# A change to a kernel

A Trainium2 kernel in Tile. Each change is traced through the code before it is run; then its result is given, and at the end why.

## The inputs

From the reference program:

~~~python
D_MODEL = 1024
BATCH = 1
SEQ = 256
DEPTH = 2
N_EVEN = (DEPTH + 1) // 2
N_ODD = DEPTH // 2
DN_ALPHA = (2.0 * DEPTH) ** 0.25
DN_BETA = (8.0 * DEPTH) ** -0.25
LN_EPS = 1e-5
NEG = -1e30
Q_BLOCK = 128
GM_WIDTH = D_MODEL // 2
GM_GROUPS = 4
GM_GROUP_DIM = GM_WIDTH // GM_GROUPS
GM_CHUNK = 128
MLA_HEADS = 8
MLA_NOPE = 64
MLA_ROPE = 32
MLA_V = 64
MLA_Q_RANK = D_MODEL // 4
MLA_KV_RANK = D_MODEL // 8
ROPE_BASE = 10000.0
AB_IN = 2 * GM_WIDTH + MLA_Q_RANK + MLA_KV_RANK + MLA_ROPE
AB_MIX = GM_WIDTH + MLA_HEADS * MLA_V
AB_SPLITS = (GM_WIDTH, 2 * GM_WIDTH, 2 * GM_WIDTH + MLA_Q_RANK,
             2 * GM_WIDTH + MLA_Q_RANK + MLA_KV_RANK)
NSA_HEADS = 16
NSA_GROUPS = 2
NSA_HPG = NSA_HEADS // NSA_GROUPS
NSA_DH = 64
NSA_CMP_LEN = 32
NSA_CMP_STRIDE = 16
NSA_CMP_HIDDEN = 256
NSA_SEL_LEN = 64
NSA_TOPK = 8
NSA_SEL_QBLOCK = 64
NSA_WINDOW = 512
NSA_BRANCHES = 3
NSA_KV = NSA_GROUPS * NSA_DH
C_MIX = NSA_HEADS * NSA_DH
NSA_FORCE = 1e4
MOE_GROUPS = 4
TOP_K = 2
def setup_inputs(seed=0):
    out = dict(first_inputs(seed))
    for name, value in second_inputs(seed + 1).items():
        if name != "x":
            out[name + "_2"] = value
    return out
def setup_inputs(seed=0):
    import zlib
    import numpy as np
    out = dict(_drawn_inputs(seed))
    spreads = {}
    factors = {'ab_gm_ln_b': 3.218,
     'ab_mla_q_norm': 4.335,
     'c_gate_b': 2.726,
     'mlstm_b_i_2': 45.608,
     'mlstm_norm_w_2': 3.019,
     'norm_xattn_w_2': 8.0,
     'norm_mem_w_2': 3.113,
     'norm_final_w_2': 8.411}
    for name, (base, spread) in spreads.items():
        noise = np.random.default_rng([zlib.crc32(name.encode()), seed]).standard_normal(out[name].shape)
        drawn = base * np.exp(spread * noise) if base else spread * noise
        out[name] = __import__('jax').numpy.asarray(drawn.astype(out[name].dtype))
    for name, factor in factors.items():
        out[name] = (out[name] * factor).astype(out[name].dtype)
    return out
~~~

## The kernel

This version passes the check below. Parts that the changes do not touch are left out, as marked.

~~~python
import itertools
import math
from contextlib import ExitStack, contextmanager
import numpy as np
import concourse.bass as bass
import concourse.tile as tile
from concourse import mybir
F32 = mybir.dt.float32
F32R = mybir.dt.float32r
BF = mybir.dt.bfloat16
I32 = mybir.dt.int32
U32 = mybir.dt.uint32
# ... lines 13 to 16 left out
D = 1024
# ... lines 18 to 120 left out
def _prepare(inp):
# ... lines 122 to 160 left out
    def units(gate, up, down):
        n, u = gate.shape[0], gate.shape[2] // 256
# ... lines 163 to 171 left out
    def ff(x):
        return x.reshape((-1,) + x.shape[-2:])
# ... lines 174 to 226 left out
class Builder:
    def __init__(self, tc, ctx, aps, out):
        self.tc, self.nc, self.a, self.out = tc, tc.nc, aps, out
        nc = self.nc
        self.const = ctx.enter_context(tc.tile_pool(name="const", bufs=1))
        self.state = ctx.enter_context(tc.tile_pool(name="state", bufs=1))
        self.ring = ctx.enter_context(tc.tile_pool(name="ring", bufs=RING))
        self.psum = ctx.enter_context(tc.tile_pool(name="ps", bufs=8, space=bass.MemoryType.PSUM))
        self.row = ctx.enter_context(tc.tile_pool(name="row", bufs=3))
        self.tmp = ctx.enter_context(tc.tile_pool(name="tmp", bufs=2))
# ... lines 237 to 243 left out
        first = [("ab_in", 0, k0, ks, 416) for k0, ks in _slots(D, 416)]
        self.early[first[0]] = self.load(*first[0])
        nc.sync.dma_start(self.x[:, 1, :], aps["x"][128:256, :])
        for f in first[1:]:
# ... lines 248 to 250 left out
        self.identb = self.const.tile([128, 128], BF, name="identb")
        nc.vector.tensor_copy(self.identb, self.ident)
        self.identr = self.const.tile([128, 128], F32R, name="identr")
        nc.vector.tensor_copy(self.identr, self.ident)
        self.mnegb = self.const.tile([128, 128], BF, name="mnegb")
        nc.vector.tensor_copy(self.mnegb, self.c("mneg"))
        self.trib = self.const.tile([128, 128], BF, name="trib")
        nc.vector.tensor_tensor(self.trib, self.c("low"), self.ident, op=OP.subtract)
        self.onesb = self.const.tile([128, 128], BF, name="onesb")
# ... lines 260 to 272 left out
    def bank(self, *shape, dt=F32):
        n = 1
        for d in shape:
            n *= d
        t = self.psum.tile([128, 512], F32, name="ps")
        v = t[:, :n]
        if len(shape) == 2:
            v = v.rearrange("p (a b) -> p a b", a=shape[0])
        elif len(shape) == 3:
            v = v.rearrange("p (a b c) -> p a b c", a=shape[0], b=shape[1])
        return v
# ... lines 284 to 290 left out
    def copy(self, dst, src, scale=1.0):
        self.flip ^= 1
        if self.flip:
            return self.nc.scalar.activation(dst, src, AF.Copy, scale=scale)
# ... lines 295 to 297 left out
    def copy_act(self, dst, src):
        return self.nc.scalar.activation(dst, src, AF.Copy)
    def split(self, h, l, src):
        return [self.nc.scalar.activation(h, src, AF.Copy),
                self.nc.vector.tensor_tensor(l, src, h.bitcast(F32), op=OP.subtract)]
    def rsqrt(self, v, shape, name="rs"):
        nc = self.nc
        y = self.tmp.tile([128] + shape, F32, name=name)
        t = self.tmp.tile([128] + shape, F32, name=name + "t")
        nc.vector.tensor_scalar(y.bitcast(I32), v.bitcast(I32), -0.5, 1597463007.0,
                                op0=OP.mult, op1=OP.add)
        for _ in range(3):
# ... lines 310 to 313 left out
    def rsqrt1(self, v, name):
        nc = self.nc
        y = self.tmp.tile([128, 1], F32, name=name)
        t = self.tmp.tile([128, 1], F32, name=name + "t")
# ... lines 318 to 340 left out
    def load_split(self, name, b, ks0=None, after=None):
        K, blocks = DENSE[name]
        nb = blocks[b]
        for k0, ks in _slots(K, nb):
            if ks0 not in (None, k0):
                continue
            w = self.load(name, b, k0, ks, nb)
            for p0 in range(0, ks, 2):
                n = min(2, ks - p0)
                h = self.spl.tile([128, 1024], F32R, name="wh")[:, :n * nb].rearrange(
                    "p (k n) -> p k n", k=n)
                lo = self.spl.tile([128, 1024], F32R, name="wl")[:, :n * nb].rearrange(
                    "p (k n) -> p k n", k=n)
                with self.behind(after and after(k0 + p0)):
                    self.split(h, lo, w[:, p0:p0 + n, :])
                for k in range(n):
                    yield k0 + p0 + k, h[:, k, :], lo[:, k, :]
    def mm3(self, ps, xt, k, t, wh, wl, first, last):
        mm = self.nc.tensor.matmul
        xh, xl = xt
        mm(ps, xh[:, k, t], wh, start=first, stop=False)
        mm(ps, xh[:, k, t], wl, start=False, stop=False)
        mm(ps, xl[:, k, t], wh, start=False, stop=last)
    def dense_a(self, xt, name, b):
        K, blocks = DENSE[name]
        nb, kt = blocks[b], K // 128
        ps = [self.bank(nb) for _ in range(2)]
        for k, wh, wl in self.load_split(name, b):
            for i in range(2):
                self.mm3(ps[i], xt, k, slice(i * 128, (i + 1) * 128), wh, wl, k == 0, k == kt - 1)
        return ps
    def dense_t(self, xt, name, b, ready):
        K, blocks = DENSE[name]
        nb, kt = blocks[b], K // 128
        after = ready(0)
        ws = list(self.load_split(name, b, after=lambda k: after[0] if k < FIRST else after[1]))
        for i in range(2):
            if i:
                ready(i)
            ps = self.bank(nb)
            for k, wh, wl in ws:
                self.mm3(ps, xt, k, slice(i * 128, (i + 1) * 128), wh, wl, k == 0, k == kt - 1)
            yield i, ps
    def dense_b(self, xt, name, b):
        xh, xl = xt
        K, blocks = DENSE[name]
        nb, kt = blocks[b], K // 128
        nch = nb // 128
        ps = [self.bank(2, 256) for _ in range(-(-nch // 2))]
        mm = self.nc.tensor.matmul
        for k, wh, wl in self.load_split(name, b):
            for c in range(nch):
                o = ps[c // 2][:, c % 2, :]
                f = slice(c * 128, (c + 1) * 128)
                mm(o, wh[:, f], xh[:, k, :], start=(k == 0 and c % 2 == 0), stop=False,
                   skip_group_check=True)
                mm(o, wh[:, f], xl[:, k, :], start=False, stop=False, skip_group_check=True)
                mm(o, wl[:, f], xh[:, k, :], start=False, stop=(k == kt - 1), skip_group_check=True)
            yield
        return [ps[c // 2][:, c % 2, :] for c in range(nch)]
    @contextmanager
    def behind(self, ins):
        with ExitStack() as st:
            for i in ins or ():
                st.enter_context(self.tc.issue_after(i.ins))
            yield
    def new_xt(self):
        return (self.state.tile([128, 8, 256], F32R, name="xth"),
                self.state.tile([128, 8, 256], F32R, name="xtl"))
    def transpose_in(self, xt, i, k0, src, copy=None):
        h, lo = xt
        out = []
        t = slice(i * 128, (i + 1) * 128)
        kt = src.shape[1] // 128
        for k in range(0, kt, 4):
            n = min(4, kt - k)
            ps = self.bank(n, 128)
            for a in range(n):
                self.nc.tensor.transpose(ps[:, a, :], src[:, (k + a) * 128:(k + a + 1) * 128], self.ident)
            d = slice(k0 + k, k0 + k + n)
            if lo is None:
                out.append((copy or self.copy)(h[:, d, t], ps))
# ... lines 423 to 428 stand in the diff
        nh = -(-n // 512)
        st = self.tmp.tile([128, 2, 2, 6], F32, name="st")
        mv = self.tmp.tile([128, 2, 2], F32, name="mv")
        v = self.tmp.tile([128, 2], F32, name="var")
        for i in range(2):
            for h in range(nh):
                nc.vector.bn_stats(st[:, i, h, :], r[:, i, h * 512:min(n, (h + 1) * 512)])
            nc.vector.bn_aggr(mv[:, i, :], st[:, i, :nh, :])
        return mv, v
    def stats(self, r, i, b):
        if b == 0 and i == 0:
            self.st = self.tmp.tile([128, 2, 2, 6], F32, name="st")
# ... lines 441 to 457 stand in the diff
            c = slice(h * 512, (h + 1) * 512)
            nc.vector.scalar_tensor_tensor(src[:, i, c], src[:, i, c], mv[:, 0:1], g[:, c],
                                           op0=OP.subtract, op1=OP.mult)
        for h in range(2):
            c = slice(h * 512, (h + 1) * 512)
            last = nc.vector.scalar_tensor_tensor(self.x[:, i, c], src[:, i, c], rs, b[:, c],
                                                  op0=OP.mult, op1=OP.add)
        if i == 1:
            self.pending = None
        return [last]
# ... lines 468 to 474 stand in the diff
        for i in range(2):
            self.ln_tile(i)
    def squares(self, src, i, b, junk):
        if b == 0 and i == 0:
            self.ss = self.tmp.tile([128, 2, 2], F32, name="ss")
        self.nc.scalar.activation(junk, src[:, i, b * 512:(b + 1) * 512], AF.Square,
                                  accum_out=self.ss[:, i, b:b + 1])
    def rms_tile(self, dst, src, i, w):
        nc = self.nc
        v = self.tmp.tile([128, 1], F32, name=f"var{i}")
        nc.vector.tensor_tensor(v, self.ss[:, i, 0:1], self.ss[:, i, 1:2], op=OP.add)
        nc.vector.tensor_scalar(v, v, 2.0 ** 26 / D, 2.0 ** 26 * 1e-6, op0=OP.mult, op1=OP.add)
        rs = self.rsqrt1(v, f"rs{i}")
        for h in range(2):
            c = slice(h * 512, (h + 1) * 512)
            last = nc.vector.scalar_tensor_tensor(dst[:, c], src[:, c], rs, w[:, c], op0=OP.mult,
                                                  op1=OP.mult)
        return last
    def rms_into(self, xt, dst, w):
# ... lines 494 to 500 stand in the diff
            done.append(self.rms_tile(dst[i], self.x[:, i, :], i, w))
            last = self.transpose_in(xt, i, 0, dst[i])
            return first, [last[-1]]
        return ready
    def causal_mask(self, out, n=1):
        rhs = self.mnegb if n == 1 else self.mnegb[:, None, :].to_broadcast([128, n, 128])
        self.nc.tensor.matmul(out, self.identb, rhs, start=False, stop=True, skip_group_check=True)
    def softmax(self, ps, nb, pool, rsum, bufs):
        nc = self.nc
        n = ps.shape[2]
        m = pool.tile([128, 4], F32, name="smax", bufs=4)
        nc.vector.tensor_reduce(m[:, :nb], ps, axis=AX.X, op=OP.max, negate=True)
        p = pool.tile([128, 512], F32, name="sp", bufs=bufs)[:, :nb * n]
        for j in range(nb):
            nc.scalar.activation(p[:, j * n:(j + 1) * n], ps[:, j, :], AF.Exp, bias=m[:, j:j + 1],
                                 accum_out=rsum[:, j:j + 1])
        return p
    def attend(self, jobs, pool, bufs):
        live = []
        for n in range(len(jobs) + 2):
            if n < len(jobs):
                scores, sums, _ = jobs[n]
                live.append([self.softmax(ps, ps.shape[1], pool, r, bufs)
                             for ps, r in zip(scores(), sums)])
                yield
            if 1 <= n <= len(jobs):
                live[n - 1] = [self.p_transposed(p, pool, bufs) for p in live[n - 1]]
                yield
            if n >= 2:
                for b, pt in enumerate(live[n - 2]):
                    jobs[n - 2][2](b, pt)
                yield
    @staticmethod
    def run(gen):
        while True:
            try:
                next(gen)
            except StopIteration as e:
                return e.value
    @staticmethod
    def turns(*gens):
        gens = list(gens)
        while gens:
            for g in list(gens):
                for _ in range(g[1]):
                    try:
                        next(g[0])
                    except StopIteration:
                        gens.remove(g)
                        break
                    yield
    def p_transposed(self, p, pool, bufs):
        m = p.shape[1] // 128
        ps = self.bank(m, 128)
        for j in range(m):
            self.nc.tensor.transpose(ps[:, j, :], p[:, j * 128:(j + 1) * 128], self.ident)
        pt = pool.tile([128, 512], F32, name="pt", bufs=bufs)[:, :m * 128].rearrange(
            "p (a b) -> p a b", a=m)
        self.copy(pt, ps)
        return pt
    def moments(self, norm, i, b, junk):
        if norm == "ln":
            self.stats(self.x, i, b)
        else:
            self.squares(self.x, i, b, junk)
    def residual_part(self, xt, name, k0, scale):
        for b in range(2):
            ps = [self.bank(512) for _ in range(2)]
            n = 0
            for k, wh, wl in self.load_split(name, b, k0):
                for i in range(2):
                    self.mm3(ps[i], xt, k, slice(i * 128, (i + 1) * 128), wh, wl, n == 0, n == 3)
                n += 1
                yield
            for i in range(2):
                x = self.x[:, i, b * 512:(b + 1) * 512]
                self.nc.vector.scalar_tensor_tensor(x, x, scale, ps[i], op0=OP.mult, op1=OP.add)
    def residual_last(self, xt, name, k0, norm, ready):
        ws = [list(self.load_split(name, b, k0)) for b in range(2)]
        for i in range(2):
# ... lines 581 to 589 left out
    def ab_mixer(self):
        nc, tc = self.nc, self.tc
        mm, tr = nc.tensor.matmul, nc.tensor.transpose
        with tc.tile_pool(name="ab", bufs=1) as wk, \
                tc.tile_pool(name="abs", bufs=SPLIT) as self.spl:
# ... lines 595 to 627 left out
            for i, ps in self.dense_t(xt, "ab_in", 0,
                                      lambda i: (self.transpose_in(xt, i, 0, self.x[:, i, :])[:0],) * 2):
                nc.scalar.activation(cc[:, i, :], ps, AF.Copy)
# ... lines 631 to 688 left out
            cb = cos[:, :, None, :].to_broadcast([128, 2, 9, 16])
            sb = sin[:, :, None, :].to_broadcast([128, 2, 9, 16])
# ... lines 691 to 696 left out
            for i in range(2):
                nc.vector.tensor_copy(kk[:, i, :, 64:96],
                                      q[:, i, 8:9, 64:96].to_broadcast([128, 8, 32]))
            mv, var = self.layer_norm(v, None, None)
            nc.vector.tensor_scalar(var, mv[:, :, 1], 1e-5, None, op0=OP.add)
            rs = self.rsqrt(var, [2])
            ws = wk.tile([128, 4, 128], F32, name="ws")
            nc.gpsimd.tensor_tensor(ws, self.s("gm_ws").rearrange("p (g t) -> p g t", g=4),
                                    self.c("low")[:, None, :].to_broadcast([128, 4, 128]), op=OP.mult)
            for i in range(2):
                nc.vector.scalar_tensor_tensor(v[:, i, :], v[:, i, :], mv[:, i, 0:1], gg,
# ... lines 708 to 720 left out
            o = [self.bank(8, 64) for _ in range(2)]
# ... lines 722 to 758 left out
            def ready(i):
                nc.vector.reciprocal(rsum[i], rsum[i])
                nc.vector.tensor_tensor(yb[:, i, :].rearrange("p (h d) -> p h d", h=8), o[i],
                                        rsum[i][:, :, None].to_broadcast([128, 8, 64]), op=OP.mult)
# ... lines 763 to 765 left out
    def nsa_mixer(self):
        nc, tc = self.nc, self.tc
        mm, tr = nc.tensor.matmul, nc.tensor.transpose
        with tc.tile_pool(name="nsa", bufs=1) as wk, \
                tc.tile_pool(name="nsas", bufs=SPLIT) as self.spl:
# ... lines 771 to 773 left out
            def ready(i):
                last = ln(i)
                last = last, self.transpose_in(xt, i, 0, self.x[:, i, :])[-1:]
                return last
# ... lines 778 to 785 left out
            for c in range(2):
# ... lines 787 to 796 left out
                nc.vector.tensor_tensor(
                    b[:, :, :, 0:15], win,
                    self.s("cpos", c * 16, 16)[:, :, None, None].to_broadcast([128, 16, 2, 15]), op=OP.add)
# ... lines 800 to 816 left out
            def compress():
# ... lines 818 to 845 left out
                for g in range(2):
                    ps = self.bank(64)
                    rep = wk.tile([128, 2, 8, 16], F32, name="rep", bufs=2)
                    nc.vector.tensor_copy(rep, hT[:, :, 1, g:g + 1, :].to_broadcast([128, 2, 8, 16]))
# ... lines 850 to 853 left out
                    nc.vector.tensor_tensor(vb, ps[:, None, :].to_broadcast([128, 8, 64]),
                                            self.c("bd")[:, :, None].to_broadcast([128, 8, 64]),
# ... lines 856 to 859 left out
            def compressed(g):
# ... lines 861 to 874 left out
                nc.vector.tensor_tensor(sc, ps, cn[:, :, None, :].to_broadcast([128, 2, 8, 16]), op=OP.add)
                mx = wk.tile([128, 2, 8], F32, name="mx", bufs=2)
                mb = mx[:, :, :, None].to_broadcast([128, 2, 8, 16])
# ... lines 878 to 884 left out
                nc.vector.tensor_tensor(sc, sc, cv[:, :, None, :].to_broadcast([128, 2, 8, 16]), op=OP.mult)
# ... lines 886 to 904 left out
            def job(g, i, h):
                nk = (i + 1) * 128
                m = 2 - i
                def scores():
                    while g not in asked:
                        next(aside)
                    if h == 0:
                        obs[g, i] = [self.bank(8, 64) for _ in range(2)]
                    pss = [self.bank(2 * m, nk) for _ in range(2)]
# ... lines 914 to 935 left out
            def merge(g, i):
# ... lines 937 to 939 left out
                for br in range(2):
# ... lines 941 to 944 left out
                    cb = cf[:, :, None].to_broadcast([128, 8, 64])
# ... lines 946 to 1001 left out
        ps = self.bank(3, n)
# ... lines 1003 to 1012 left out
    def rounds(self, wk, mxc, first):
# ... lines 1014 to 1016 left out
        nc.vector.tensor_scalar(c[:, 0:1], mxc, float(first) + 0.5, None, op0=OP.is_ge)
        nc.vector.tensor_scalar(c[:, 1:2], mxc, float(first) + 128.5, None, op0=OP.is_ge)
# ... lines 1019 to 1021 left out
    def overflow(self, ri, srcs, pm, wgt, acc, n, first, nunits, fetch, norm):
# ... lines 1023 to 1025 left out
        with tc.If(nr > 0):
            with tc.tile_pool(name="ovf", bufs=1) as wk:
                fst = wk.tile([128, 1], F32, name="fst")
                cur = wk.tile([128, 1], F32, name="cur")
                nc.vector.memset(fst, float(first))
                with tc.For_i(0, nr, 1):
                    nc.vector.memset(cur, 0.0)
                    with tc.For_i(0, n, 1) as e:
# ... lines 1034 to 1038 left out
                        eb = eq[:, None, :].to_broadcast([128, 2, n])
# ... lines 1040 to 1067 left out
                        yp = [self.bank(512) for _ in range(2)]
# ... lines 1069 to 1127 left out
    def mem_kv(self, l, pool):
# ... lines 1129 to 1134 left out
        ss = self.tmp.tile([128, 2], F32, name="ss")
        v = self.tmp.tile([128, 2], F32, name="var")
# ... lines 1137 to 1141 left out
        for i in range(2):
            nc.scalar.activation(me[i], me[i], AF.Copy, scale=rs[:, i:i + 1])
        for k in range(0, 8, 2):
            ps = self.bank(2, 256)
            for a in range(2):
# ... lines 1147 to 1149 left out
                nc.scalar.activation(mT[:, k + a, :], ps[:, a, :], AF.Copy,
# ... lines 1151 to 1153 left out
        ps = [self.bank(2, 256) for _ in range(2)]
# ... lines 1155 to 1162 left out
        for c in range(2):
            nc.scalar.activation(kv[:, c * 512:(c + 1) * 512], ps[c].rearrange("p a t -> p (a t)"),
                                 AF.Copy)
# ... lines 1166 to 1168 left out
        for i in range(2):
# ... lines 1170 to 1173 left out
            nc.scalar.activation(kv[:, i * 512:(i + 1) * 512], ps, AF.Copy)
        nc.gpsimd.dma_start(out[:, 1, :], kv)
    @staticmethod
    def pump(gen, n):
        for _ in range(n):
            next(gen, None)
    def moe1(self, l):
# ... lines 1181 to 1183 left out
        with tc.tile_pool(name=f"m1r{l}", bufs=1) as rk:
            with tc.tile_pool(name=f"m1{l}", bufs=1) as wk, \
                    tc.tile_pool(name=f"m1w{l}", bufs=EXTRA) as self.extra:
# ... lines 1187 to 1191 left out
                sel = wk.tile([128, 2, 32], BF, name="sel")
                wgt = rk.tile([128, 2, 32], F32, name="wgt")
                for i in range(2):
                    self.ln_tile(i)
                    xT = wk.tile([128, 8, 128], F32, name="xg", bufs=2)
                    last = self.transpose_in((xT, None), 0, 0, x[:, i, :], self.copy_act)
# ... lines 1198 to 1207 left out
                    nc.vector.tensor_tensor(le.rearrange("p (g e) -> p g e", g=4),
                                            lg[:, i, 8:40].rearrange("p (g e) -> p g e", g=4),
                                            pen[:, :, None].to_broadcast([128, 4, 8]), op=OP.add)
# ... lines 1211 to 1220 left out
                with self.behind(last):
# ... lines 1222 to 1224 left out
                mxc, _ = self.positions(wk, sel, 32, pm)
                def gather(n):
                    G = wk.tile([128, 2, 4, 32], F32R, name="G", bufs=2)
                    for i in range(2):
                        nc.vector.tensor_tensor(
                            G[:, i], self.c("iota", 0, 32)[:, None, :].to_broadcast([128, 4, 32]),
                            pm[:, i, n * 4:(n + 1) * 4, None].to_broadcast([128, 4, 32]),
# ... lines 1232 to 1259 left out
                for n in range(8):
# ... lines 1261 to 1284 left out
                    yp = [self.bank(512) for _ in range(2)]
# ... lines 1286 to 1314 left out
    def hybrid(self, l):
        nc, tc = self.nc, self.tc
        mm, tr = nc.tensor.matmul, nc.tensor.transpose
        with tc.tile_pool(name=f"hy{l}", bufs=1) as wk:
# ... lines 1319 to 1339 left out
            nc.vector.tensor_tensor_scan(F, self.c("ones").to_broadcast([128, 256]), ab, 0.0, op0=OP.mult, op1=OP.add)
# ... lines 1341 to 1351 left out
            nc.scalar.activation(Fh, F, AF.Copy, scale=-1.0)
# ... lines 1353 to 1359 left out
            for c in range(4):
                nc.scalar.activation(pad[:, c, 3:259], ps[c], AF.Copy)
# ... lines 1362 to 1403 left out
            def mlstm():
                for hp in range(2):
                    pm = self.bank(2, 256)
                    for a in range(2):
                        h = 2 * hp + a
                        mm(pm[:, a, :], self.ident[64:68, 64 + h:65 + h].to_broadcast([4, 128]), M, start=True,
                           stop=True)
                    pss = [self.bank(384) for _ in range(2)]
# ... lines 1412 to 1436 left out
                    nc.scalar.activation(hm[:, :, 2 * hp:2 * hp + 2, :], ps, AF.Copy)
                    yield
            def mlstm_norm():
# ... lines 1440 to 1446 left out
                def by_head(t):
                    return t[:, :, :, None].to_broadcast([128, 2, 4, 64])
# ... lines 1449 to 1456 left out
                nc.vector.tensor_tensor(h2f, h2f, mnr[:, None, :].to_broadcast([128, 2, 256]), op=OP.mult)
                nc.vector.tensor_tensor(cat[:, :, 0:256], h2f, so, op=OP.mult)
            def conv_norm():
                ct = wk.tile([128, 2, 256], F32, name="sg")
                for i in range(2):
# ... lines 1462 to 1464 left out
                    nc.scalar.activation(ct[:, i, :], ps, AF.Copy)
                mv, var = self.layer_norm(ct, None, None)
                nc.vector.tensor_scalar(var, mv[:, :, 1], 1e-6, None, op0=OP.add)
                rs = self.rsqrt(var, [2])
                for i in range(2):
                    nc.vector.scalar_tensor_tensor(ct[:, i, :], ct[:, i, :], mv[:, i, 0:1], clw,
# ... lines 1471 to 1475 left out
            def job(i, c):
                nk = (i + 1) * 128
                def scores():
                    if c == 0:
                        obs[i] = self.bank(8, 64)
                    pss = [self.bank(2, nk) for _ in range(2)]
# ... lines 1482 to 1486 left out
                    for a in range(2):
                        for b in range(2):
                            h = 2 * (c + b) + a
                            for f in (Fh, Fl):
                                mm(pss[a][:, b, :], self.identr[:, 64 + h:65 + h].to_broadcast([128, 128]),
# ... lines 1492 to 1494 left out
                def values(a, pt):
# ... lines 1496 to 1500 left out
                    if (c, a) == (2, 1):
                        nc.vector.reciprocal(rsum[i], rsum[i])
                        nc.vector.tensor_tensor(
                            cat[:, i, 512:1024].rearrange("p (c a d) -> p a c d", c=4, a=2),
                            obs[i].rearrange("p (c a) d -> p a c d", a=2),
                            rsum[i][:, :, :, None].to_broadcast([128, 2, 4, 64]), op=OP.mult)
# ... lines 1507 to 1519 left out
    def xattn(self, l):
        nc, tc = self.nc, self.tc
        mm, tr = nc.tensor.matmul, nc.tensor.transpose
        with tc.tile_pool(name=f"xa{l}", bufs=1) as wk:
# ... lines 1524 to 1535 left out
            def job(i, h):
# ... lines 1537 to 1544 left out
                def values(b, pt):
# ... lines 1546 to 1549 left out
                    if h == 2:
                        nc.vector.reciprocal(rsum[i], rsum[i])
                        nc.vector.tensor_tensor(o2[:, i, :].rearrange("p (h d) -> p h d", h=4), obs[i],
                                                rsum[i][:, :, None].to_broadcast([128, 4, 128]),
# ... lines 1554 to 1573 left out
    def swiglu_units(self, units, wk, ready=None):
        nc = self.nc
        mm, tr = nc.tensor.matmul, nc.tensor.transpose
        def down(un, w, hT):
            _, _, _, nt, y, first, last, _, after = un
            ws = self.split_slot(w)
            steps = [(x, i) for x in ws for i in range(nt)]
            if last:
                steps.sort(key=lambda v: v[1])
            for n, ((ch, wh, wl), i) in enumerate(steps):
                c, nn = divmod(ch, 2)
                self.mm3(y()[i][nn], hT, c, slice(i * 128, (i + 1) * 128), wh, wl, first and c == 0,
                         last and c == 1)
                if last and n % 4 == 3:
                    after(i)
        prev = None
        for un in units:
            table, idx, xt, nt, y, first, last, ahead, after = un
# ... lines 1592 to 1594 left out
            gu = [self.bank(512) for _ in range(nt)]
# ... lines 1596 to 1623 left out
    def ffn(self):
        nc, tc = self.nc, self.tc
        with tc.tile_pool(name="ffn", bufs=1) as wk:
            nrm = [wk.tile([128, D], F32, name="nrm", bufs=2) for _ in range(2)]
            xt = self.new_xt()
            y = [[self.bank(512) for _ in range(2)] for _ in range(2)]
# ... lines 1630 to 1637 left out
    def moe2(self):
# ... lines 1639 to 1641 left out
        with tc.tile_pool(name="m2r", bufs=1) as rk:
            with tc.tile_pool(name="m2", bufs=1) as wk:
# ... lines 1644 to 1647 left out
                sel = wk.tile([128, 2, 8], BF, name="sel")
                wgt = rk.tile([128, 2, 8], F32, name="wgt")
                for i in range(2):
                    self.rms_tile(hx[i], x[:, i, :], i, nw)
                    xT = wk.tile([128, 8, 128], F32, name="xgh", bufs=2)
                    last = self.transpose_in((xT, None), 0, 0, hx[i], self.copy_act)
# ... lines 1654 to 1660 left out
                with self.behind(last):
# ... lines 1662 to 1665 left out
                marks = [placed, last[-1]]
                ri = self.rounds(rk, mxc, 128)
                st, yb = {}, {}
                def prep(e):
# ... lines 1670 to 1675 left out
                    for src, dst in zip((xh, xl), xg):
                        for k in range(0, 8, 4):
# ... lines 1678 to 1682 left out
                            nc.scalar.activation(dst[:, k:k + 4, :], ps, AF.Copy)
# ... lines 1684 to 1690 left out
                    nc.scalar.activation(St, ps, AF.Copy)
# ... lines 1692 to 1694 left out
                    ws = wk.tile([128, 1], F32, name="ws", bufs=2)
                    nc.vector.tensor_copy(ws, ps)
                    st[e] += [St, ws]
                def start(e):
                    yb[e] = [[self.bank(512) for _ in range(2)]]
                def finish(e):
                    _, St, ws = st.pop(e)
                    yp, = yb.pop(e)
                    yh = wk.tile([128, D], F32R, name="yh", bufs=1)
                    yl = wk.tile([128, D], F32R, name="yl", bufs=1)
                    for nn in range(2):
                        nf = slice(nn * 512, (nn + 1) * 512)
                        nc.scalar.activation(yh[:, nf], yp[nn], AF.Copy, scale=ws)
                        nc.vector.scalar_tensor_tensor(yl[:, nf], yp[nn], ws, yh[:, nf].bitcast(F32),
                                                       op0=OP.mult, op1=OP.subtract)
                    yield
                    for i in range(2):
                        for nn in range(2):
                            nf = slice(nn * 512, (nn + 1) * 512)
                            ps = self.bank(512)
                            mm(ps, St[:, i * 128:(i + 1) * 128], yh[:, nf], start=True, stop=False)
                            mm(ps, St[:, i * 128:(i + 1) * 128], yl[:, nf], start=False, stop=True)
                            nc.vector.tensor_tensor(x[:, i, nf], x[:, i, nf], ps, op=OP.add)
                            if e == 7:
                                self.moments("rms", i, nn, ps)
                coming, going = [prep(0)], []
                def ahead(e, u):
                    if u == 0:
                        start(e)
                    if u == 1 and coming:
                        self.run(coming.pop())
                    if u == 1 and going:
                        self.run(going.pop())
                    if u == 2 and e < 7:
                        coming.append(prep(e + 1))
                    if u > 3 and coming:
                        next(coming[0], None)
                def after(e):
                    g = finish(e)
                    if e < 7:
                        next(g)
                        going.append(g)
                    else:
                        self.run(g)
                self.pump(coming[0], 5)
                self.swiglu_units(
                    [("wm2", e * 11 + u, (lambda e=e: st[e][0]), 1, (lambda e=e: yb[e]), u == 0, u == 10,
                      (lambda e=e, u=u: ahead(e, u)), (lambda i, e=e: after(e)))
                     for e in range(8) for u in range(11)], wk, lambda i: (marks, marks))
            def fetch(w, e, u):
                for s in range(3):
                    nc.gpsimd.dma_start(w[:, 4 * s:4 * s + 4, :], self.a["wm2"][
                        bass.ds(e * 11 + u, 1), s].rearrange("o p (a f) -> (o p) a f", a=4))
                return lambda c, nn: 2 * c + nn
            self.overflow(ri, [xh.bitcast(F32), xl.bitcast(F32)], pm, wgt, x, 8, 128, 11, fetch, "rms")
    def final(self):
        nc, tc = self.nc, self.tc
        with tc.tile_pool(name="fin", bufs=1) as wk:
            r = wk.tile([128, 2, D], F32, name="r")
            w = self.rows("nfin")
            for i in range(2):
                self.rms_tile(r[:, i, :], self.x[:, i, :], i, w)
                nc.sync.dma_start(self.out[i * 128:(i + 1) * 128, :], r[:, i, :])
    def store_x(self):
        for i in range(2):
            self.nc.sync.dma_start(self.out[i * 128:(i + 1) * 128, :], self.x[:, i, :])
    def phases(self):
        return [lambda: self.ab_mixer(),
                lambda: self.moe1(0),
                lambda: self.nsa_mixer(),
                lambda: self.moe1(1),
                lambda: self.hybrid(0),
                lambda: self.xattn(0),
                lambda: self.ffn(),
                lambda: self.hybrid(1),
                lambda: self.xattn(1),
                lambda: self.moe2(),
                lambda: self.final()]
RING = 8
EXTRA = 7
# ... lines 1775 to 1780 stand in the diff
        b = Builder(tc, ctx, aps, out)
        if first:
            b.nc.sync.dma_start(b.sm, aps["sm"])
        for l in range(2):
            if first > 1 + 2 * l and last > 5 + 3 * l:
                with tc.tile_pool(name=f"pre{l}", bufs=1) as wk:
                    b.run(b.mem_kv(l, wk))
        if first >= 4:
            with tc.tile_pool(name="pre", bufs=1) as wk:
                j = wk.tile([128, 512], F32, name="j")
                for i in range(2):
                    for h in range(2):
                        b.squares(b.x, i, h, j)
        spl = ExitStack()
        for n, f in enumerate(b.phases()[:last]):
            if n == 4:
                b.spl = spl.enter_context(tc.tile_pool(name="spl", bufs=SPLIT))
            if n == 8:
                b.extra = spl.enter_context(tc.tile_pool(name="m2w", bufs=EXTRA2))
            if n >= first:
                f()
            if n == 9:
                spl.close()
        if last < 11:
            b.settle()
            b.store_x()
        spl.close()
def kernel(**inputs):
    import concourse.bacc as bacc
    from concourse.bass_utils import run_bass_kernel_spmd
    arrays = {f"in_{k}": v for k, v in _prepare(inputs).items()}
    nc = bacc.Bacc("TRN2", target_bir_lowering=False, num_devices=1)
    aps = {k[3:]: nc.dram_tensor(k, a.shape, mybir.dt.from_np(a.dtype), kind="ExternalInput").ap()
           for k, a in arrays.items()}
    out = nc.dram_tensor("out_0_dram", (S, D), F32, kind="ExternalOutput").ap()
    with tile.TileContext(nc, schedule_with_timeline_sim=True) as tc:
        build(tc, aps, out)
    r = run_bass_kernel_spmd(nc, [arrays], core_ids=[0])
    return r.results[0]["out_0_dram"].reshape(1, S, D)
~~~

## The check

Each version is built for the chip and then run in the instruction-level simulator with its race detector on. The run must end, and the outputs must be finite and agree with the reference within bounds. A version can fail by a data race, a semaphore race, a deadlock, NaN or inf, wrong values, a read of memory that it has not written, or a refusal by the build. The simulator fills memory that was never written with NaN and refuses most reads of bytes that still belong to an earlier tile. Tile gives a tile its slot at its first write; tiles of one tag take their slots in the order in which the code first writes them, while other ready work may be reordered; a deadlock over slots is found when the kernel is built. The race detector takes semaphore waits and drains, with what follows from them, as order. Queue order serves between TensorE's matmuls and transposes, except in the row-tile case below; on another engine it does not order a compute instruction's write after an earlier compute instruction's read, whatever the distance. It also counts as data races, when nothing orders them, two engines on one PSUM bank and 32-partition quadrant, reads included; two matmuls from different row tiles of one tiling mode into one bank and quadrant; and two Pool instructions in which different Q7 cores both read or both write the same 16 partitions, the cores being counted from each operand's start partition. A wait on an engine's compute instruction covers its earlier compute instructions. Most reads of SBUF or PSUM bytes last written under another tensor's name are refused, padding included.

## Change 1, to the kernel above

~~~diff
--- before.py
+++ after.py
@@ -423,6 +423,13 @@
             else:
                 out += self.split(h[:, d, t], lo[:, d, t], ps)
         return out
+    def warm(self, t, n):
+        ps = self.bank(4, 128)
+        w = self.tmp.tile([128, 1], BF, name="warm")
+        self.nc.scalar.activation(w, t, AF.Copy)
+        for _ in range(n):
+            self.nc.tensor.matmul(ps[:1], w, self.identb[:, None, :].to_broadcast([128, 4, 128]),
+                                  start=True, stop=True)
     def layer_norm(self, r, g, b):
         nc = self.nc
         n = r.shape[2]
@@ -441,17 +448,19 @@
         self.nc.vector.bn_stats(self.st[:, i, b, :], r[:, i, b * 512:(b + 1) * 512])
     def ln_later(self, src, g, b, eps):
         self.pending = src, g, b, eps
-    def ln_tile(self, i, after=()):
+    def ln_tile(self, i, after=(), warm=0):
         if self.pending is None:
             return []
         with self.behind(after):
-            return self._ln_tile(i)
-    def _ln_tile(self, i):
+            return self._ln_tile(i, warm)
+    def _ln_tile(self, i, warm):
         nc = self.nc
         src, g, b, eps = self.pending
         mv = self.tmp.tile([128, 2], F32, name=f"mv{i}")
         v = self.tmp.tile([128, 1], F32, name=f"var{i}")
         nc.vector.bn_aggr(mv, self.st[:, i])
+        if warm:
+            self.warm(mv[:, 0:1], warm)
         nc.vector.tensor_scalar(v, mv[:, 1:2], eps, 2.0 ** 26, op0=OP.add, op1=OP.mult)
         rs = self.rsqrt1(v, f"rs{i}")
         for h in range(2):
@@ -468,7 +477,7 @@
     def ln_tiles(self):
         last = []
         def tile(i):
-            last[:] = self.ln_tile(i, last)
+            last[:] = self.ln_tile(i, last, 0 if i else WARM[0])
             return list(last)
         return tile
     def settle(self):
@@ -494,7 +503,7 @@
         late = self.pending is not None
         done = []
         def ready(i):
-            first = self.ln_tile(i, done) if late else []
+            first = self.ln_tile(i, done, 0 if i else WARM[1]) if late else []
             if late:
                 for b in range(2):
                     self.squares(self.x, i, b, dst[i][:, b * 512:(b + 1) * 512])
@@ -1775,6 +1784,7 @@
 EXTRA2 = 3
 SPLIT = 4
 FIRST = 2
+WARM = [12, 20]
 W = [2, 1, 2, 2, 1, 2, 2, 1, 8, 1, 1, 1, 1]
 def build(tc, aps, out, first=0, last=11):
     with ExitStack() as ctx:
~~~

### Trace

1. The hunks in order.
 - `warm(self, t, n)` is new. It takes one PSUM tile of tag "ps" (8 slots), one SBUF tile of new tag "warm" in `tmp` (`[128, 1]` BF, bufs=2), does one ScalarE Copy and `n` matmuls into `ps[:1]`.
 - `ln_tile` and `_ln_tile` gain the argument `warm`. After `bn_aggr`, `self.warm(mv[:, 0:1], warm)` runs if it is nonzero.
 - `ln_tiles` passes `WARM[0]` for i = 0 and 0 for i = 1.
 - `rms_into.ready` passes `WARM[1]` for i = 0 and 0 for i = 1.
 - The constant `WARM = [12, 20]` is added at module level.

2. Names and arguments. Are they bound? `WARM` is looked up when `tile(0)` or `ready(0)` runs, inside `build`, after the module has loaded. `moe1` calls `self.ln_tile(i)` and the loop before `squares` does the same. Both take `warm=0`, so `if warm:` skips. `_ln_tile(self, i, warm)` has no default, but the printed caller supplies it. With i = 0 the value is 12 or 20; with i = 1 it is `0 if i else ...` = 0. This closes.

3. Shapes of the matmul. `self.bank(4, 128)` gives n = 512 and a view `[128, 4, 128]` of a `[128, 512]` F32 tile, exactly one 2 KiB bank. `ps[:1]` is `[1, 4, 128]`, partition 0. The stationary operand `w` is `[128, 1]`: K = 128, M = 1. The moving operand `self.identb[:, None, :].to_broadcast([128, 4, 128])` has 128 partitions and 4 × 128 = 512 columns, step 0 in the middle dim. The output is lhsT.T @ rhs = `[1, 512]`, which matches.
 The limit of 512 moving columns and one bank per matmul from the Trainium skill (PSUM, the four rules) is met exactly. Both inputs are bf16, the output is fp32 in PSUM, and both inputs are in SBUF. `causal_mask` forms the same kind of operand, `self.mnegb[:, None, :].to_broadcast([128, n, 128])`. A source may repeat elements; the destination names each once.

4. Who writes the bytes read?
 - `mv` is written whole by `nc.vector.bn_aggr(mv, self.st[:, i])` just before, two elements per partition; `mv[:, 0:1]` is the mean on all 128 partitions.
 - `w` is written whole by the activation under its own name before any matmul. Each is a tracked pair across engines, so Tile emits the DVE to ACT and ACT to PE waits.
 - `identb` is written in `Builder.__init__` by `nc.vector.tensor_copy(self.identb, self.ident)`, in `const` with bufs=1 for the whole kernel.
 There is no unwritten read. The source statistics are those that the LN itself uses, so a bad mean would already appear in `x`.

5. The ACT instruction. Does Copy into a bf16 SBUF tile need anything new? The same `AF.Copy` form is used by `copy_act`. Its output goes to SBUF, so the 4-byte rule for PSUM writes does not apply. Input is `[128, 1]` F32 at an aligned offset. Closed.

6. PSUM result that nobody reads. The tile has 12 or 20 accessors, all TensorE, so its release waits only on them. Trips: matmul 1 writes `[1, 512]` with start and stop; matmul 6 overwrites it; the last (12 or 20) overwrites it again. These are writes of one engine with the same K = 128 position, so no different row tiles meet; queue order serves. A bank given next to another tile waits on that release. The previous owner's ScalarE or VectorE readers must end before matmul 1, again through the slot release. For these matmuls a bank conflict would need another live tile in their bank, which Tile does not give.

7. Accumulate bits. Can the warm matmul spoil a later group? By the Trainium skill (PSUM) `first_mm` clears bits over the whole bank on the written quadrant and the write sets them there: quadrant 0, 512 columns. The next tile in that bank may find bits set in partitions 0-31.
 The printed groups open with a start of their own: `mm3(... k == 0 ...)`, `start=(k == 0 and c % 2 == 0)` in `dense_b`. For c = 1 of `dense_b`, the c = 0 start has cleared the whole bank over all four quadrants, so its first write overwrites. The bits persist from all former matmuls anyway, and any tile of 128 partitions leaves more of them set than this one does. Could a warm tile land in a bank with an open group? That group's tile would still be live and hold the slot. Closed.

8. Slots of "ps" and a deadlock. Tiles of the tag are first written in code order, so matmul 1 must get a slot before any later bank is written. Warm depends on `mv`, then on `self.st`, then on `x` as updated by the former phase: only instructions earlier in the code. A deadlock needs 8 earlier tiles live whose last accessor stands later in the code than the warm call.
 - `dense_t`: `after = ready(0)` precedes `ps = self.bank(nb)`, so its own banks are not yet taken. At `ready(1)`, warm is 0.
 - `nsa_mixer`: `last = ln(i)` comes before the transposes of that tile.
 - `ffn`: `y` makes 4 `tile()` calls first, but none is written until `down`, so none holds a slot. Even if 4 `y` and 2 `gu` counted, that is 6 of 8, leaving room.
 - `mem_kv` is a generator pumped beside other phases and can hold `ps = [self.bank(2, 256) for _ in range(2)]`, 2 banks, across a yield. That leaves 6.
 Lines 1319 to 1339 of `hybrid`, 1524 to 1535 of `xattn` and 1592 to 1594 are left out; nothing printed there shows 8 held banks. No cycle follows.

9. Tag "warm": bufs=2, one tile per `ln_tile(0)` with a nonzero `warm`. A third write by ScalarE would wait for the first tile's last matmul. That matmul depends on nothing later. No cycle.

10. The NoSync edges. `with self.behind(after)` encloses `_ln_tile`, so could warm's ACT or PE instructions be tied behind something later? At i = 0, `last` is `[]` in `ln_tiles` and `done` is `[]` in `rms_into`, because `done.append` follows. `for i in ins or ()` enters nothing. At i = 1 no warm is traced. `_ln_tile` still returns `[last]`, the VectorE instruction, so callers' marks are unchanged.

11. Lifetimes in LN. `mv` gets an additional ScalarE reader. It is not overwritten within `_ln_tile`; the later readers are `mv[:, 1:2]` and `mv[:, 0:1]`. The next tile of `mv0` in its slot waits on its release. Values of `x` do not depend on `w` or the warm bank.

12. Space. The new tag costs 2 slots, padded to 32 bytes each: 64 bytes per partition. The total cannot be formed from the printed lines, and the growth is small. PSUM stays at 8 banks.

13. Weighing. The additions write only scratch that nothing outside `warm` reads. The riskiest new access is matmul 1 into a fresh "ps" slot, which could wait on slots; it closes on `after = ready(0)` standing before `ps = self.bank(nb)`, and on the at most 6 other banks counted. The forecast is that the version passes; the remaining doubt lies in the slot pressure of the omitted call sites.

Verdict before the run: it passes the check (chance of passing: 92 in 100).

### Result

The version passed the check.

## Why change 1 passed

A near version produced NaN or inf:

~~~text
NonfiniteError: the PE array's copy of I-5854's weights has 1 nan elements, 0.1953125%
~~~

From that version to this one:

~~~diff
--- before.py
+++ after.py
@@ -426,7 +426,8 @@
     def warm(self, t, n):
         ps = self.bank(4, 128)
-        t = t.bitcast(BF)
+        w = self.tmp.tile([128, 1], BF, name="warm")
+        self.nc.scalar.activation(w, t, AF.Copy)
         for _ in range(n):
-            self.nc.tensor.matmul(ps[:t.shape[1]], t, self.identb[:, None, :].to_broadcast([128, 4, 128]),
+            self.nc.tensor.matmul(ps[:1], w, self.identb[:, None, :].to_broadcast([128, 4, 128]),
                                   start=True, stop=True)
     def layer_norm(self, r, g, b):
@@ -460,5 +461,5 @@
         nc.vector.bn_aggr(mv, self.st[:, i])
         if warm:
-            self.warm(mv, warm)
+            self.warm(mv[:, 0:1], warm)
         nc.vector.tensor_scalar(v, mv[:, 1:2], eps, 2.0 ** 26, op0=OP.add, op1=OP.mult)
         rs = self.rsqrt1(v, f"rs{i}")
~~~

The weakest place is what feeds the PE array in `warm`. `w` is a fresh `[128, 1]` BF tile written by `self.nc.scalar.activation(w, t, AF.Copy)`. That instruction reads the fp32 mean `mv[:, 0:1]` and converts its value, so a finite mean of ordinary size gives a finite bf16 weight.

The near version had `t = t.bitcast(BF)` on the whole of `mv`. A `[128, 2]` F32 tile then becomes `[128, 4]` BF, or 512 weights. The message's 0.1953125% is exactly 1 of 512. Half of those elements are the low 16 bits of an fp32 number. These are mantissa bits, and any pattern with eight ones in the bf16 exponent field and a nonzero fraction reads as NaN. The likely source is one such low half, though the message does not name the element.

Two things decide the case: the code's reinterpretation against conversion, and the simulator's refusal, seen in the message, of NaN in loaded weights even though nobody reads the product.

Otherwise the new matmuls stay in one bank (4 × 128 = 512 fp32) and are all TensorE writes. At i = 0, `dense_t` runs `after = ready(0)` before `ps = self.bank(nb)`, so its own bank is not yet held.

The trace in hindsight. The forecast was right. Step 4 decided most of it: `mv` and `w` are written before they are read, and the mean is the one the layer norm uses. Step 5 checked the Copy only for legality. It did not say that Copy converts the value while a bitcast would expose the low halves of fp32 words, which is the risk the near version met. One remark in step 7 is too wide: a 128-partition tile such as `self.bank(64)` sets at most 64 columns in each of four quadrants, fewer than the 512 columns that the warm tile sets in quadrant 0. The step's conclusion does not need it, because it rests on the later groups opening with their own start or, as for c = 1 of `dense_b`, behind a start that has cleared the whole bank. Step 8 rested in part on left-out lines of `hybrid`, `xattn` and `swiglu_units`, and step 12 formed no total. The pass settles slot pressure, space and the build for this version in the checker; it says nothing about the chip.

To carry over. When a change feeds scratch matmuls with data at hand, check that the operand is converted and not bitcast from fp32 to bf16, because the low halves can be NaN patterns and the simulator checks loaded weights even if the result is never read.
